# A change to a kernel

A Trainium2 kernel in raw Bass. Each change is traced through the code before it is run; then its result is given, and at the end why.

## The inputs

From the reference program:

~~~python
D_MODEL = 1024
BATCH = 1
SEQ = 256
DEPTH = 2
GRID_W = 64
CTX_LEN = 256
N_MIXERS = 3
N_MOD = 9
D_FF = 2816
MACARON_W = 0.5
NORM_EPS = 1e-6
NEG_INF = -1e9
DA_HEADS = 8
DA_HEAD_DIM = 64
DA_Q_BLOCK = 128
ROPE_BASE = 10000.0
ROPE_PAIRS = DA_HEAD_DIM // 4
NA_HEADS = 16
NA_HEAD_DIM = D_MODEL // NA_HEADS
NA_ROWS = 8
NA_COLS = 16
RW_HEAD = 64
RW_HEADS = D_MODEL // RW_HEAD
RW_DECAY_LORA = 64
RW_AAA_LORA = 64
RW_GATE_LORA = 160
RW_LN_EPS = 64e-5
RMS_EPS = 1e-6
Q_BLOCK = 128
MLA_HEADS = 4
MLA_NOPE = 64
MLA_ROPE = 32
MLA_V = 64
MLA_Q_LORA = 256
MLA_KV_LORA = 128
MLA_WIDTH = MLA_HEADS * MLA_V
ROPE_THETA = 10000.0
GDN_HEADS = 4
GDN_DK = 128
GDN_DV = 128
GDN_CONV = 4
GDN_CHUNK = 64
GDN_WIDTH = GDN_HEADS * GDN_DV
MOBA_HEADS = 4
MOBA_DH = 64
MOBA_BLOCK = 256
MOBA_TOPK = 3
MOBA_WIDTH = MOBA_HEADS * MOBA_DH
T5_BUCKETS = 32
T5_MAX_DIST = 2048
MIX_WIDTH = MLA_WIDTH + GDN_WIDTH + MOBA_WIDTH
IN_COLS = sum(IN_SIZES)
_drawn_inputs = setup_inputs
def setup_inputs(seed=0):
    out = dict(first_inputs(seed))
    for name, value in second_inputs(seed + 1).items():
        if name != "x":
            out[name + "_2"] = value
    return out
def setup_inputs(seed=0):
    import zlib
    import numpy as np
    out = dict(_drawn_inputs(seed))
    spreads = {}
    factors = {'da_subln_g': 3.15,
     'na_rpb': 5.884,
     'norm_w_2': 6.126,
     'mla_q_norm_2': 8.0,
     'mla_kv_norm_2': 8.0,
     'gdn_norm_w_2': 8.0,
     't5_table_2': 3.663,
     'final_norm_w_2': 2.808}
    for name, (base, spread) in spreads.items():
        noise = np.random.default_rng([zlib.crc32(name.encode()), seed]).standard_normal(out[name].shape)
        drawn = base * np.exp(spread * noise) if base else spread * noise
        out[name] = __import__('jax').numpy.asarray(drawn.astype(out[name].dtype))
    for name, factor in factors.items():
        out[name] = (out[name] * factor).astype(out[name].dtype)
    return out
~~~

## The kernel

This version passes the check below. Parts that the changes do not touch are left out, as marked.

~~~python
from contextlib import ExitStack, contextmanager
import numpy as np
import concourse.bass as bass
from concourse import mybir
F32 = mybir.dt.float32
F32R = mybir.dt.float32r
ALU = mybir.AluOpType
ACT = mybir.ActivationFunctionType
AX = mybir.AxisListType
P = 128
D = 1024
DC = D // P
CTX, SEQ = 256, 256
T = CTX + SEQ
TT = T // P
LAYERS = 2
# ... lines 17 to 69 left out
    tok = np.arange(SEQ)
# ... lines 71 to 108 left out
STAT_W = 112
# ... lines 110 to 113 left out
    def up(self, k=1):
        self.n += k
        return self.now()
# ... lines 117 to 122 left out
    def take(self):
        bank = self.first + self.n % self.count
        free = self.n // self.count
        if self.turn is not None:
            free = self.turn + free
        return bank, self.up(), free
# ... lines 129 to 131 left out
        before = [t.n for t, _ in tallies]
# ... lines 133 to 144 left out
def build(nc, A, out, const, tab_dram, rows_dram):
    with ExitStack() as ctx:
        def sb(name, shape):
            return ctx.enter_context(nc.sbuf_tensor(name, shape, F32))
        def sem(name):
            return ctx.enter_context(nc.semaphore(name))
        banks = ctx.enter_context(nc.psum_tensor("banks", [P, 8, 512], F32))
        psum = [banks[:, b, :] for b in range(8)]
        hT = sb("hT", [P, DC, T])
# ... lines 154 to 159 left out
        yT = sb("yT", [P, DC, T])
# ... lines 161 to 164 left out
        vec = sb("vec", [P, 4, P])
# ... lines 166 to 171 left out
        stat = sb("stat", [P, 2, 32])
# ... lines 173 to 209 left out
        bigc = big[:, :].rearrange("p (c t) -> p c t", t=T)
# ... lines 211 to 217 left out
        stage = yT[:, :, :].rearrange("p a b -> p (a b)").rearrange("p (m n) -> p m n", n=D)
# ... lines 219 to 267 left out
        V_C, V_CC, V_NW = 96, 104, 112
        V_FIN, V_SUB, V_Q, V_KV, V_GN = 72, 80, 81, 85, 87
# ... lines 270 to 300 left out
        out_done = sem("out_done")
        gemm_full = sem("gemm_full")
        gemm_free = [sem(f"gemm_free{b}") for b in range(4)]
        small_full = sem("small_full")
# ... lines 305 to 307 left out
        vec_step = sem("vec_step")
        act_step = sem("act_step")
        t5_set = sem("t5_set")
        h_ready = sem("h_ready")
# ... lines 312 to 315 left out
        sq_ready = sem("sq_ready")
        var_ready = sem("var_ready")
# ... lines 318 to 339 left out
        hb_free = [sem(f"hb_free{b}") for b in range(8)]
        hw_full = sem("hw_full")
# ... lines 342 to 378 left out
        hprob_ready = sem("hprob_ready")
        hprobT_ready = sem("hprobT_ready")
        y_taken = sem("y_taken")
        y_scaled = sem("y_scaled")
        v_hyb = sem("v_hyb")
# ... lines 384 to 390 stand in the diff
        p_ready = sem("p_ready")
        v_ready = sem("v_ready")
        on_ready = sem("on_ready")
        block = ctx.enter_context(nc.Block())
        def da_items():
            for h in range(8):
                for t in range(TT):
                    nk = CTX if t < CTX // P else T
                    yield dict(
                        q=[bigc[64 * j:64 * j + 64, h, t * P:t * P + P] for j in range(2)],
                        k=[bigc[64 * j:64 * j + 64, 8 + h, 0:nk] for j in range(2)], nk=nk, scale=0.125,
                        v=[vtok[:, kt, h * P:h * P + P] for kt in range(nk // P)], rows=(0, P), cols=t * P)
        def na_items():
            for p in range(NA_H // 2):
                for t in range(SEQ // P):
                    yield dict(
                        q=[bigc[64 * j:64 * j + 64, p, CTX + t * P:CTX + t * P + P] for j in range(2)],
                        k=[bigc[64 * j:64 * j + 64, 8 + p, :] for j in range(2)], pair=p, tile=t,
# ... lines 409 to 426 left out
        HY_BLOCKS = [5, 7, 6, 14, 4, 3, 0, 11, 1, 9, 8, 2, 15, 13, 12, 10]
# ... lines 428 to 462 left out
        def hy_products():
            plan, uses, full = {}, [0] * 8, dict.fromkeys("wg", 0)
            def take(key, kind, taken, counted=1):
                full[kind] += counted
                plan[key] = (taken, [uses[b] for b in taken], full[kind])
                for b in taken:
                    uses[b] += 1
            for l in range(LAYERS):
                for tok, taken in HY_PE_BANKS:
                    if tok[0] == "W":
                        b = HY_BLOCKS.index(tok[1])
                        if b == 0:
                            take((l, "W", tok[1]), "w", [0, 1])
                            take((l, "W", HY_BLOCKS[1]), "w", [2])
                        elif tok[2] == 0:
                            take((l, "W", tok[1]), "w", [(b + 1) % 2])
                    elif tok[0] == "O":
# ... lines 480 to 487 stand in the diff
        HP, HB_USES = hy_products()
        FIN_BANKS = ((0, 1), (7, 2))
        HY_DIAGS = [tok for tok in HY_DVE if tok[0] in ("Di", "Md", "Fd")]
        HY_STATS = [tok for tok in HY_DVE if tok[0] in ("St", "Ms", "Fs")]
        def hy_diag(tok):
            a = {"Di": lambda g, p: (8 * g + 4 * p, 4), "Md": lambda p: (16 + 2 * p, 2), "Fd": lambda p: (24 + 4 * p, 4)}[tok[0]](*tok[1:])
            return (*a, diags[HY_DIAGS.index(tok) % 2])
        HALF_W = STAT_W // 2
# ... lines 496 to 520 left out
            def take(key, bank=None, counted=1):
                nonlocal full, turn
                full += counted
                if bank is None:
                    bank = turn % 2
                    turn += 1
                plan[key] = (bank, uses[bank], full)
                uses[bank] += 1
# ... lines 529 to 545 left out
        GA, GA_USES = da_products()
# ... lines 547 to 563 left out
        NG, NG_USES = na_products()
# ... lines 565 to 587 left out
        def _(sp):
            sp.dma_start(cst[:, 0:FIRST_TABLES], const[:, 0:FIRST_TABLES]).then_inc(const_in, 16)
            def ada_piece(m):
                n, s = HEAD_PIECE[m], HEAD_SLOT[m]
                sp.dma_start(adaw[s], ada_cols[0][:, :, n * ADA_N:(n + 1) * ADA_N]).then_inc(ada_in[s], 16)
            sp.dma_start(stage[:, 0:2, :], A["ctx"][0].rearrange("(m p) n -> p m n", p=P)).then_inc(x_in, 16)
            sp.dma_start(stage[:, 2:4, :], A["x"][0].rearrange("(m p) n -> p m n", p=P)).then_inc(x_in, 16)
            ada_piece(0)
            nblk = Tally()
            def block_in(s, pairs):
                b = nblk.now()
                if not isinstance(b, int) or b >= 2:
                    sp.wait_ge(w_lo, b - 1)
                nblk.up()
                for dst, src in pairs:
                    sp.dma_start(dst, src).then_inc(w_in[s], 16)
            def stream(n, parts):
# ... lines 605 to 609 left out
                if nblk.n == 0:
# ... lines 611 to 614 left out
                    sp.wait_ge(ada_full, 1)
                    ada_piece(4)
                    sp.dma_start(cst[:, FIRST_TABLES:], const[:, FIRST_TABLES:]).then_inc(tables_in, 16)
# ... lines 618 to 637 left out
            for st in run:
# ... lines 639 to 648 left out
                elif st == "da":
                    sp.wait_ge(line_ready, 1)
                    sp.dma_start(tab_dram, tline).then_inc(line_out, 16)
# ... lines 652 to 655 left out
                elif st == "na":
                    w = A["na_w_in"][0].rearrange("(k p) n -> p k n", p=P)
                    base = A["na_rpb"][0, 0, 0, 0:1]
                    def tables(hh, ts=range(2)):
                        for t in ts:
                            into = rawb_in[hh] if hh or t else rawb_first
                            for rr in range(2):
# ... lines 663 to 665 left out
                                sp.dma_start(rawb[t][hh][64 * rr:64 * rr + 64], src).then_inc(into, 16)
                    for b in range(12):
                        block_in(b % 2, columns(w, DC, 256, (D, 0, 2 * D)[b % 3])(b % 2, b // 3))
                        if b == 2:
                            sp.wait_ge(u_ready, U_BEFORE_NA - 2 * DC + 4)
                            tables(0, [0])
                        elif b == 3:
                            sp.wait_ge(u_ready, U_BEFORE_NA)
# ... lines 674 to 676 left out
                        elif b == 9:
                            sp.wait_ge(bias_ready, 2 * HH // 2 - 1)
                            sp.wait_ge(line_out, 16)
                            src = bass.AP(tensor=tab_dram.tensor, offset=tab_dram.offset, ap=[[1, P], [TAB, 5], [1, SEQ]])
                            sp.dma_start(brev[:, :, :], src).then_inc(brev_in, 16)
                    stream(4, columns(A[st + "_w_out"][0].rearrange("(k p) n -> p k n", p=P), DC, 256))
                elif st.startswith("hy"):
                    l = int(st[2])
                    w = A["w_in_2"][l].rearrange("(k p) n -> p k n", p=P)
                    for n, blk in enumerate(HY_BLOCKS):
# ... lines 687 to 692 left out
                        if n == 1:
                            if l == 0:
                                sp.wait_ge(on_ready, 16)
                            else:
                                sp.wait_ge(u_ready, U_BEFORE_HY1)
                            sp.dma_start(wuq, A["mla_w_uq_2"][l].rearrange("(a p) n -> p a n", p=P)).then_inc(mla_in, 16)
                            sp.dma_start(wukv, A["mla_w_ukv_2"][l]).then_inc(mla_in, 16)
                    w = A["w_out_2"][l].rearrange("(k p) n -> p k n", p=P)
# ... lines 701 to 710 stand in the diff
            a = rootR[:, j, t:t + 1]
            return bass.AP(tensor=a.tensor, offset=a.offset, ap=[a.ap[0], [0, P]])
        def wide(ap, m):
            return bass.AP(tensor=ap.tensor, offset=ap.offset, ap=[ap.ap[0], ap.ap[1], [0, m]])
        def shape_of(st):
            return (CTX, [1]) if st in ("ffn11", "na") else (0, [0, 1])
        def triple(st, k):
            return ring3[:, 0 if k == 0 else 1 + k % 2] if st.startswith("ffn") else bigc[:, 3 * k:3 * k + 3, :]
        SUB = {"ffn00": (0, 0), "da": (0, 1), "ffn01": (0, 2), "ffn10": (1, 0), "na": (1, 1), "ffn11": (1, 2)}
        ident, flip, ones, upto = c("ident"), c("flip"), c("ones"), c("upto")
        STEPS = MLA_QK ** -0.5
        @block.tensor
        def _(pe):
            gemm, small, opsum = Banks(0, 4), Banks(4, 2), Banks(6, 2)
            tl = {k: Tally() for k in ("u", "g", "w", "sq", "sum", "diag", "qkv", "v", "probn", "probT", "bias", "on",
                                       "vh", "aa", "ada", "adat", "p", "sq2", "half")}
            mm = nc.tensor.matmul
# ... lines 728 to 765 left out
            def sbank():
                return bank(small, small_free)
            def stats(groups, nt):
                o = sbank()
                for g, parts in enumerate(groups):
                    for t in range(nt):
                        for k, a in enumerate(parts):
                            ins = mm(o[:, g * nt + t:g * nt + t + STAT_W], a[:, t * P:t * P + P], ones[:, 0:STAT_W],
                                     start=(k == 0), stop=(k == len(parts) - 1))
                ins.then_inc(small_full, 1)
# ... lines 776 to 782 left out
            def own_stats():
                o = sbank()
                for k in (4, 5, 6, 7, None):
                    if k is None:
                        pe.wait_ge(sum_ready, tl["sum"].up())
                    else:
                        pe.wait_ge(sq_ready, k + 1)
# ... lines 790 to 794 left out
                ins.then_inc(small_full, 1)
# ... lines 796 to 816 left out
                        unit(0, 2)
                        ada_turn()
                        for e in range(1, 4):
                            unit(e, 2)
                return ins
            def first_sums():
# ... lines 823 to 830 stand in the diff
                spread(SEQ)
            def postnorm(st, c0):
                total, last8 = triple(st, 0), triple(st, DC - 1)
                l, sub = SUB[st]
                assert gemm.n % gemm.count == 0
                def column_sums(b, src, by, first=True, last=True):
                    for t in range((T - c0) // P):
                        a = c0 + t * P
                        ins = mm(psum[b][:, t * P:t * P + STAT_W], src[:, a:a + P], by(a // CTX),
                                 start=first and t == 0, stop=last and t == (T - c0) // P - 1)
                    return ins
                def all_ones(s):
                    return ones[:, 0:STAT_W]
                def one_and_gate2(s):
                    return wide(gate2[:, s, :], HALF_W)
                def gate(s):
                    return wide(coefG[:, 3 * l + sub, DC - 1, s:s + 1], STAT_W)
# ... lines 848 to 852 left out
                pe.wait_ge(sq_ready, tl["sq"].up(DC))
# ... lines 854 to 869 left out
            def product3(o, parts):
                for n, (a, b, wait) in enumerate(parts):
                    if wait is not None:
                        pe.wait_ge(*wait)
                    ins = product_step(o, a, b, n == 0, n == len(parts) - 1)
                return ins
# ... lines 876 to 914 left out
            def da_heads():
# ... lines 916 to 919 left out
                def ga(*key):
                    slot, before, _ = GA[key]
# ... lines 922 to 931 left out
                for n in DA_STEPS:
# ... lines 933 to 965 left out
                    if h is not None:
                        pe.wait_ge(sq_ready, tl["sq"].up())
# ... lines 968 to 1016 left out
            def na_heads():
# ... lines 1018 to 1021 left out
                def unit_bank(m):
                    slot, before, _ = NG["unit", m]
# ... lines 1024 to 1034 left out
                for m in NA_STEPS:
                    g, i = da_unit(m)
                    n, j = divmod(m, 2)
                    if m == NA_TURN:
                        slot, before, _ = NG["turn", m]
# ... lines 1040 to 1103 left out
            def hybrid(l):
# ... lines 1105 to 1112 left out
                def take(*key):
                    taken, uses, _ = HP[(l, *key)]
                    for b, n in zip(taken, uses):
                        if n:
                            pe.wait_ge(hb_free[b], n)
                    return psum[taken[0]]
# ... lines 1119 to 1128 left out
                for tok in HY_PE:
                    kind, *at_ = tok
                    if kind == "W":
# ... lines 1132 to 1134 left out
                        if b == 0:
# ... lines 1136 to 1146 left out
                            ins.then_inc(hw_full, 1)
# ... lines 1148 to 1169 left out
                        if j or width <= P:
                            ins.then_inc(hw_full, 1)
# ... lines 1172 to 1187 left out
                    elif kind in ("Di", "Fd"):
                        _, _, d = hy_diag(tok)
                        pe.wait_ge(hd_ready, l * len(HY_DIAGS) + HY_DIAGS.index(tok) + 1)
                        o = take(*tok)
                        mm(o, ones, d, start=True, stop=True).then_inc(hg_full, 1)
# ... lines 1193 to 1199 left out
                    elif kind == "Cu":
                        pe.wait_ge(gate_set, l + 1)
                        o = take(*tok)
                        mm(o[:, 0:GN], upto, gs[:, 9, :], start=True, stop=True).then_inc(hg_full, 1)
# ... lines 1204 to 1231 left out
                    elif kind == "P":
# ... lines 1233 to 1239 left out
                        taken = HP[(l, *tok)][0]
# ... lines 1241 to 1286 left out
                    elif kind == "Md":
                        _, _, d = hy_diag(tok)
                        pe.wait_ge(hd_ready, l * len(HY_DIAGS) + HY_DIAGS.index(tok) + 1)
                        o = take(*tok)
                        mm(o[:, 0:SEQ], ones, d[:, 0:SEQ], start=True, stop=True).then_inc(hg_full, 1)
# ... lines 1292 to 1312 left out
                    elif kind == "Mv":
# ... lines 1314 to 1317 left out
                        mm(o, ckv[:, t * P:t * P + P], wukv[:, :], start=True, stop=True).then_inc(hg_full, 1)
# ... lines 1319 to 1359 left out
                    elif kind == "Av":
# ... lines 1361 to 1368 left out
                        for kt in range(t + 1):
                            for j in range(2):
                                ins = mm(o[64 * j:64 * j + 64, 0:P], it["v"][j][kt], hprobT[:, i % 2, j, kt, :],
                                         start=(kt == 0), stop=(kt == t))
                        ins.then_inc(hg_full, 1)
                    elif kind == "O":
                        b, j = at_
                        cols = slice(j * P, j * P + P)
                        if b == 0:
                            if j == 0:
                                w["out"] = weights(0, DC, 256)
                                w["two"] = [take("O", 0, c_) for c_ in range(2)]
                            pe.wait_ge(u_ready, u0 + DC + count(0, HY_DVE, "V", 2 * j))
                            for k in (2 * j, 2 * j + 1):
                                for c_ in range(2):
                                    ins = product_step(w["two"][c_][:, 0:SEQ], both(w["out"], k, slice(c_ * P, c_ * P + P)),
                                                       both(u2, k, slice(CTX, T)), k == 0, k == DC - 1)
                            if j == 3:
                                ins.then_inc(hw_full, 1)
# ... lines 1388 to 1397 stand in the diff
            pe.wait_ge(x_in, 32)
            for k in range(DC):
                if k == 4:
                    pe.wait_ge(vec_in, 16 * 12)
                    o = sbank()
                    for j, r in enumerate((128, 89, 72, 96)):
                        ins = nc.tensor.transpose(o[:, j * P:j * P + r], vraw[0:r, j, :], ident[0:r, 0:r])
                    ins.then_inc(small_full, 1)
                b, _, _ = gemm.take()
                if k >= 4:
                    pe.wait_ge(h_ready, k - 3)
                o = psum[b]
                for t in range(TT):
                    ins = nc.tensor.transpose(o[:, t * P:t * P + P], stage[:, t, k * P:k * P + P], ident)
# ... lines 1412 to 1419 left out
            for st in run:
                c0, streams = shape_of(st)
                if st.startswith("ffn"):
# ... lines 1423 to 1450 left out
                    for part, kc in enumerate((F0, FC - F0)):
# ... lines 1452 to 1459 left out
                        if st == run[0] and part == 1:
# ... lines 1461 to 1464 left out
                            mm(o[0:5, 0:TAB], t5w[:, :], c("hot")[0:33, :], start=True, stop=True).then_inc(small_full, 1)
# ... lines 1466 to 1483 left out
            def final_turn(b):
                pe.wait_ge(fin_in, b + 1)
                for t in range(2):
                    bank_ = FIN_BANKS[b // 2][t]
                    if b % 2 == 0:
                        pe.wait_ge(hb_free[bank_], HB_USES[bank_])
# ... lines 1490 to 1501 left out
        def _(act):
# ... lines 1503 to 1506 left out
            def do(ins, *signals):
                ins.then_inc(act_step, 1)
                act.wait_ge(act_step, own.up())
                for s in signals:
                    act.sem_inc(s, 1)
            A_ = nc.scalar.activation
            def product(pool=None):
                pool = pool or gemm
                b, full, _ = pool.take()
                act.wait_ge(gemm_full if pool is gemm else small_full, full)
                return psum[b], (gemm_free if pool is gemm else small_free)[b - pool.first]
# ... lines 1518 to 1535 left out
            def squares(ks):
                for k in ks:
                    act.wait_ge(h_ready, tl["h"].up())
                    A_(sqx[:, k, :], hT[:, k, :], ACT.Square).then_inc(sq_ready, 1)
            def scaled(l, sub, k, streams, src=None, *free):
                for s in streams:
                    a = slice(s * CTX, s * CTX + SEQ)
                    e = slice((s - streams[0]) * CTX, (s - streams[0]) * CTX + SEQ)
                    do(A_(yT[:, k, a], yT[:, k, a] if src is None else src[:, e], ACT.Copy,
                          scale=coefG[:, 3 * l + sub, k, s:s + 1]), *([*free, gy_ready] if s == streams[-1] else []))
# ... lines 1546 to 1592 left out
            def split_head(k, c0):
                act.wait_ge(head_ready, tl["head"].up())
                A_(uR[:, 0, k, c0:T], bigc[:, k, c0:T], ACT.Copy).then_inc(uh_ready, 1)
            def da_heads():
# ... lines 1597 to 1600 left out
                for n in DA_STEPS:
# ... lines 1602 to 1611 left out
                    if i is not None:
                        slot, _, full = GA["unit", n]
# ... lines 1614 to 1646 left out
            def na_heads():
                negm0, probn0, pv0 = tl["negm"].n, tl["probn"].n, tl["pv"].n
                for m in NA_STEPS:
# ... lines 1650 to 1659 left out
                    if i is not None:
                        slot, _, full = NG["unit", m]
# ... lines 1662 to 1685 left out
                    for p in range(8):
                        if m == max(24 + p, 4 * p + 6):
                            split_head(p, CTX)
# ... lines 1689 to 1691 left out
            def hybrid(l):
                for k in range(DC):
                    act.wait_ge(n_ready, tl["n"].up())
                    A_(uR[:, 0, k, CTX:T], yT[:, k, CTX:T], ACT.Copy).then_inc(uh_ready, 1)
                act.wait_ge(v_hyb, tl["vh"].up())
                items = list(hy_items())
                def product(full_sem, *key):
                    taken, _, full = HP[(l, *key)]
                    act.wait_ge(full_sem, full)
                    return psum[taken[0]], hb_free[taken[0]]
                def by_head(o):
                    return o.rearrange("p (a n) -> p a n", n=P)
                for tok in HY_ACT:
# ... lines 1705 to 1711 stand in the diff
                        else:
                            lead_next()
                    elif kind == "We":
                        n = at_[0]
                        o, free = product(hw_full, "W", n)
                        frees = [free]
                        o3 = o.rearrange("p (a n) -> p a n", a=2)
                        if n == HY_BLOCKS[0]:
                            o3, frees = banks[:, 0:2, 0:SEQ], [hb_free[0], hb_free[1]]
                        if 3 <= n <= 8:
                            k0 = 2 * (n - 3)
                            do(A_(convin[:, k0:k0 + 2, PAD:PAD + SEQ], o3, ACT.Copy))
                            for k in range(2):
                                a = (l * CONV + CONV - 1) * 12 + k0 + k
                                do(A_(cvo[:, k0 + k, :], o3[:, k, :], ACT.Copy, scale=vec[:, 3, a:a + 1]),
                                   *([*frees, we_done] if k else []))
                        elif n == 0:
                            do(A_(cq, o3, ACT.Copy), free, we_done)
                        elif n == 1:
                            do(A_(ckv, o[:, 0:SEQ], ACT.Copy), free)
                            act.wait_ge(hg_full, HP[l, "St", 0][2])
                            do(A_(half[:, 0, :], cq, ACT.Square))
                            do(A_(half[:, 1, 0:SEQ], ckv, ACT.Square), we_done)
# ... lines 1735 to 1794 left out
                    elif kind == "Mq":
                        p = at_[0]
                        o, free = product(hg_full, *tok)
                        do(A_(mq[0:MLA_QK, 2 * p:2 * p + 2, :], o[0:MLA_QK, :].rearrange("p (a n) -> p a n", a=2), ACT.Copy,
                              scale=STEPS), free, mq_ready)
                    elif kind == "Mk":
                        p = at_[0]
                        o, free = product(hg_full, *tok)
                        do(A_(mk[0:NOPE, 2 * p:2 * p + 2, :], o[0:NOPE, :].rearrange("p (a n) -> p a n", a=2), ACT.Copy),
                           free, mk_ready)
                    elif kind == "Mv":
                        t = at_[0]
                        o, free = product(hg_full, *tok)
                        do(A_(mv[:, t, :].rearrange("p (h n) -> p h n", h=4),
                              o.rearrange("p (h n) -> p h n", h=4)[:, :, NOPE:P], ACT.Copy), free, mv_ready)
                    elif kind == "As":
# ... lines 1811 to 1813 left out
                        if i >= 2:
                            act.wait_ge(hg_full, HP[l, "At", i - 2][2])
# ... lines 1816 to 1819 left out
                    elif kind == "At":
                        i = at_[0]
                        nt = items[i]["tile"] + 1
                        if i >= 2:
                            act.wait_ge(hg_full, HP[l, "Av", i - 2][2])
                        o, free = product(hg_full, *tok)
                        do(A_(hprobT[:, i % 2, :, 0:nt, :], o.rearrange("p (h a n) -> p h a n", h=2, n=P)[:, :, 0:nt, :], ACT.Copy),
# ... lines 1827 to 1832 stand in the diff
                    elif kind == "U":
                        k = at_[0]
                        act.wait_ge(hw_full, HP[l, "W", HY_BLOCKS[-1]][2])
                        if k == 0:
                            act.wait_ge(y_taken, last(l, HY_DVE, *[("Y", i) for i in range(4)]))
                        elif k == 6:
# ... lines 1839 to 1841 left out
                        A_(uR[:, 0, k:k + 2, CTX:T], yc[:, k:k + 2, :], ACT.Copy).then_inc(uh_ready, 1)
            rows = [(0, 0, A["norm_g"].rearrange("l g (c p) -> (l g c) p", p=P)),
# ... lines 1844 to 1848 left out
                    (1, V_FIN, A["final_norm_w_2"].rearrange("(c p) -> c p", p=P)),
# ... lines 1850 to 1881 left out
            for st in run:
# ... lines 1883 to 1893 left out
                if st.startswith("ffn"):
                    w = T - c0
                    one = "p (a n) -> p a n"
                    for part, kc in enumerate((F0, FC - F0)):
# ... lines 1898 to 1900 left out
                        def gate_pair(i, first, last):
                            for s in range(2):
                                o, _ = product()
# ... lines 1904 to 1917 left out
                        with repeat(act, kc // 2 - sum(alone), (gemm, 4), (own, 6 + len(ada)), (tl["g"], 2), (tl["gm"], 2),
                                    (tl["w0"], 32), (tl["w1"], 32), (tl["split"], 2), *ada) as i:
                            ada_load(carries, n0, i)
                            for s in range(2):
                                o, _ = product()
# ... lines 1923 to 1970 left out
                elif st in ("da", "na"):
# ... lines 1972 to 1975 left out
                    for k in range(DC):
# ... lines 1977 to 1981 left out
                        A_(triple(st, k)[:, 0, c0:T], o[:, 0:T - c0], ACT.Square).then_inc(sq_ready, 1)
                        if k == DC - 1:
                            do(A_(yT[:, k, c0:T], o[:, 0:T - c0], ACT.Copy), free, y_copied)
                            lead_columns()
                        else:
                            scaled_and_squares(st, l, sub, k, streams, c0, o, free)
                    last_scaled(l, sub, streams)
                elif st.startswith("hy"):
                    hybrid(int(st[2]))
# ... lines 1991 to 1997 stand in the diff
            def root(n, a=0):
                pool.wait_ge(var_ready, var.up())
                nc.gpsimd.tensor_tensor(stat[:, 1, a:a + n], stat[:, 0, a:a + n], rep(lams[:, 7:8], n)[:, :, 0],
                                        ALU.pow).then_inc(root_ready, 1)
            root(TT, 4)
            for st in run:
# ... lines 2004 to 2007 left out
                if st in SUB:
                    c0 = CTX if st == "na" else c0
# ... lines 2010 to 2020 left out
            pool.wait_ge(var_ready, var.up())
# ... lines 2022 to 2024 left out
        def _(dve):
# ... lines 2026 to 2030 left out
            def do(ins, *signals):
                ins.then_inc(vec_step, 1)
                dve.wait_ge(vec_step, own.up())
                for s in signals:
                    dve.sem_inc(s, 1)
            def product(pool=None):
                pool = pool or gemm
                b, full, _ = pool.take()
                dve.wait_ge(gemm_full if pool is gemm else small_full, full)
                return psum[b], (gemm_free if pool is gemm else small_free)[b - pool.first]
# ... lines 2041 to 2049 left out
            def coef_in(l, sub, ks=slice(0, DC)):
                m = mod[:, l, (3 * sub + 1) * DC:(3 * sub + 2) * DC, :]
                do(stt(coefA[:, 3 * l + sub, ks], m[:, ks], 1.0, wide(v_norm(l, 2 * sub)[:, ks], 2), ALU.add, ALU.mult))
            def coef_out(l, sub):
                m = mod[:, l]
                do(stt(coefG[:, 3 * l + sub], m[:, (3 * sub + 2) * DC:(3 * sub + 3) * DC, :], 1.0 if sub == 1 else 0.5,
                       wide(v_norm(l, 2 * sub + 1), 2)))
            def two_parts(a, nt):
                do(V.tensor_copy(rootR[:, 0, 0:nt], stat[:, 1, a:a + nt]))
                do(V.tensor_tensor(rootR[:, 1, 0:nt], stat[:, 1, a:a + nt], rootR[:, 0, 0:nt].bitcast(F32), ALU.subtract), diag_ready)
            def stt(out_, in0, scalar, in1, op0=ALU.mult, op1=ALU.mult):
                return V.scalar_tensor_tensor(out=out_, in0=in0, scalar=scalar, in1=in1, op0=op0, op1=op1)
            def squares_sum():
                for k in range(1, 4):
                    dve.wait_ge(sq_ready, k + 1)
                    do(V.tensor_tensor(normsum, sqx[:, 0, :] if k == 1 else normsum, sqx[:, k, :], ALU.add))
                tl["sq"].up(DC)
                dve.sem_inc(sum_ready, 1)
            def own_variance():
                o, free = product(small)
                do(V.tensor_scalar(stat[:, 0, 4:4 + TT], o.rearrange("p (t n) -> p t n", n=P)[:, :, 0], 1.0 / D, EPS,
                                   ALU.mult, ALU.add), free, var_ready)
            def pair_variance():
# ... lines 2073 to 2079 stand in the diff
            def norm(to, c0, streams, k, rs):
                if to in SUB:
                    V.tensor_tensor(yT[:, k, c0:T], hT[:, k, c0:T], rs[:, 0:T - c0], ALU.mult).then_inc(n_ready, 1)
                else:
                    scale = vec[:, 0, V_NW + int(to[2]) * DC + k:V_NW + int(to[2]) * DC + k + 1]
                    stt(yT[:, k, CTX:T], hT[:, k, CTX:T], scale, rs[:, CTX - c0:T - c0]).then_inc(n_ready, 1)
            def low(to, streams, k):
                a = slice(CTX * streams[0], T)
# ... lines 2088 to 2090 left out
                V.tensor_tensor(uR[:, 1, k, a], yT[:, k, a], uR[:, 0, k, a].bitcast(F32),
                                ALU.subtract).then_inc(u_ready, len(streams))
            def head_norm(to):
                rs, free = product(small)
                b = tl["split"].n + 1
                def plain(k):
                    do(V.tensor_tensor(yT[:, k, :], hT[:, k, :], rs, ALU.mult))
# ... lines 2098 to 2152 left out
            def residual(st, c0, streams, chunk, to):
# ... lines 2154 to 2231 left out
                def scale(k):
                    if k == DC - 1:
                        dve.wait_ge(gy_ready, tl["gy"].up())
                    V.tensor_tensor(yT[:, k, c0:T], yT[:, k, c0:T], r[:, 0:T - c0], ALU.mult).then_inc(vec_step, 1)
                    scaled.append(own.up())
                def add(k):
                    dve.wait_ge(vec_step, scaled[k])
                    V.tensor_tensor(hT[:, k, c0:T], hT[:, k, c0:T], yT[:, k, c0:T], ALU.add).then_inc(vec_step, 1)
# ... lines 2240 to 2270 left out
            def da_heads():
                items = list(da_items())
                exp0, pv0 = tl["exp"].n, tl["pv"].n
                for n in DA_STEPS:
# ... lines 2275 to 2292 left out
                    if h is not None:
                        slot, _, full = GA["spread", h]
# ... lines 2295 to 2304 left out
                    if i is not None:
                        if i >= 4:
                            slot, _, full = GA["unit", n]
# ... lines 2308 to 2310 left out
                        if j is not None:
                            slot, _, full = GA["rot", n]
# ... lines 2313 to 2320 left out
                    if h is not None:
                        slot, _, full = GA["stats", h]
# ... lines 2323 to 2336 left out
            def na_heads():
# ... lines 2338 to 2356 left out
                for m in NA_STEPS:
# ... lines 2358 to 2381 left out
                    if i is not None:
                        if i >= 4:
                            slot, _, full = NG["unit", m]
# ... lines 2385 to 2401 left out
            def hybrid(l):
# ... lines 2403 to 2415 left out
                def product(full_sem, *key):
                    taken, _, full = HP[(l, *key)]
                    dve.wait_ge(full_sem, full)
                    return psum[taken[0]], hb_free[taken[0]]
# ... lines 2420 to 2428 left out
                def statistics(o, free, means):
# ... lines 2430 to 2432 left out
                    dve.sem_inc(var_ready, 1)
                for tok in HY_DVE:
# ... lines 2435 to 2458 left out
                    elif kind in ("Di", "Fd", "Md"):
# ... lines 2460 to 2462 left out
                        if n >= 2:
                            dve.wait_ge(hg_full, HP[(l, *HY_DIAGS[n - 2])][2])
# ... lines 2465 to 2528 left out
                    elif kind == "Lm":
# ... lines 2530 to 2533 left out
                        else:
                            dve.wait_ge(hg_full, HP[l, "L", m - 1, t][2])
                        do(V.tensor_tensor(LmT[:, a, :], LT[:, a, :], level(m), ALU.mult), lm_ready)
                    elif kind == "P":
                        m, t = at_
                        a = slice(4 * t, 4 * t + 4)
                        taken, _, full = HP[(l, *tok)]
# ... lines 2541 to 2587 left out
                    elif kind == "As":
                        i = at_[0]
                        b, nk = i % 2, items[i]["nk"]
                        o, _ = product(hg_full, *tok)
# ... lines 2592 to 2607 left out
                    elif kind == "V":
                        k = at_[0]
                        dve.wait_ge(uh_ready, tl["uh"].up())
                        V.tensor_tensor(uR[:, 1, k:k + 2, CTX:T], yc[:, k:k + 2, :],
                                        uR[:, 0, k:k + 2, CTX:T].bitcast(F32), ALU.subtract).then_inc(u_ready, 1)
                    elif kind == "Ss":
                        b = at_[0]
                        dve.wait_ge(sq_ready, tl["sq"].up(4 if b == 1 else 2))
                        do(V.tensor_tensor(two(normsum), two(normsum), yT[:, 2 * b:2 * b + 2, CTX:T], ALU.add))
                        if b == 2:
                            tl["sq"].up(2)
                            dve.sem_inc(sum_ready, 1)
# ... lines 2620 to 2635 stand in the diff
            do(V.memset(lams[:, 7:8], -0.5))
            do(V.memset(gate2[:, :, 0], 1.0))
            do(V.memset(t5w[0:32, 4:5], 0.0))
            do(V.memset(t5w[32:33, :], 1.0), t5_set)
            small.up()
            for k in range(DC):
                o, _ = product()
                copy = V.tensor_copy(hT[:, k, :], o[:, :])
                if k < DC - 1:
                    copy.then_inc(h_ready, 1)
                else:
                    do(copy, h_ready)
# ... lines 2648 to 2652 left out
            for l in range(LAYERS):
                do(V.tensor_copy(mod[:, l], wide(vec[:, 1 + l, 0:N_MOD * DC], 2)))
# ... lines 2655 to 2662 left out
            for st in run:
# ... lines 2664 to 2667 left out
                if st.startswith("ffn"):
# ... lines 2669 to 2671 left out
                    for part, kc in enumerate((F0, FC - F0)):
                        ada = [(tl["ada"], 1)] if st in ADA_STAGES else []
                        alone = [c0 > 0 and part == 0, c0 > 0]
                        def gate_pair(i, first, last):
                            for s in range(2):
                                _, free_a = product()
# ... lines 2678 to 2693 left out
                        with repeat(dve, kc // 2 - sum(alone), (gemm, 4), (own, 6 + len(ada)), (tl["silu"], 2), (tl["gh"], 2),
                                    (tl["split"], 2), *ada) as i:
                            for s in range(2):
                                if s and ada:
                                    ada_add()
                                _, free_a = product()
# ... lines 2700 to 2731 left out
                    def add(k):
# ... lines 2733 to 2784 left out
~~~

## The check

Each version is built for the chip and then run in the instruction-level simulator with its race detector on. The run must end, and the outputs must be finite and agree with the reference within bounds. A version can fail by a data race, a semaphore race, a deadlock, NaN or inf, wrong values, a read of memory that it has not written, or a refusal by the build. The simulator fills memory that was never written with NaN and refuses most reads of bytes that still belong to an earlier tile.

## Change 1, to the kernel above

~~~diff
--- before.py
+++ after.py
@@ -384,7 +384,6 @@
         fin_in = sem("fin_in")
         fin_turned = sem("fin_turned")
         last_root = sem("last_root")
-        rows_act = sem("rows_act")
         rows_dve = sem("rows_dve")
         sum_ready = sem("sum_ready")
         sq2_ready = sem("sq2_ready")
@@ -480,8 +479,10 @@
                         if tok[1] == 0 and tok[2] == 0:
                             for j in range(2):
                                 take((l, "O", 0, j), "w", [j], j)
+                        elif tok[1] == 3:
+                            take((l, *tok), "w", [(6, 3)[tok[2]]])
                         elif tok[1] and tok[2] == 0:
-                            take((l, "O", tok[1]), "w", [(2, 3, 6)[tok[1] - 1]])
+                            take((l, "O", tok[1]), "w", [1 + tok[1]])
                     else:
                         take((l, *tok), "g", taken, len(taken))
             return plan, uses
@@ -701,10 +702,9 @@
                     for b in range(4):
                         block_in(b % 2, columns(w, DC, 256)(b % 2, b))
             for t in range(2):
-                sp.wait_ge(rows_act, t + 1)
                 sp.wait_ge(rows_dve, t + 1)
-                sp.dma_start(out[0].rearrange("(m p) n -> p m n", p=P)[:, t, :], stage[:, t, :]).then_inc(out_done, 16)
-            sp.wait_ge(out_done, 32)
+                sp.dma_start(out[0].rearrange("(m p) n -> p m n", p=P)[:, t, 512:D], stage[:, t, 512:D]).then_inc(out_done, 16)
+            sp.wait_ge(out_done, 64)
         def rep(ap, m):
             return bass.AP(tensor=ap.tensor, offset=ap.offset, ap=[ap.ap[0], [0, m], ap.ap[1]])
         def column(j, t):
@@ -823,8 +823,15 @@
                 pe.wait_ge(sum_ready, tl["sum"].up())
                 stats([[normsum[:, 0:SEQ], normsum[:, SEQ:2 * SEQ]]], SEQ // P)
             def last_sums():
-                pe.wait_ge(sq_ready, tl["sq"].up(DC))
-                stats([[yT[:, DC - 2, CTX:T], yT[:, DC - 1, CTX:T]]], SEQ // P)
+                o, n = sbank(), tl["sq"].n
+                tl["sq"].up(DC)
+                for k in range(DC - 2, DC):
+                    pe.wait_ge(sq_ready, n + k + 1)
+                    for t in range(SEQ // P):
+                        a = CTX + t * P
+                        ins = mm(o[:, t * P:t * P + STAT_W], yT[:, k, a:a + P], ones[:, 0:STAT_W],
+                                 start=k == DC - 2 and t == 0, stop=k == DC - 1 and t == SEQ // P - 1)
+                ins.then_inc(small_full, 1)
             def prenorm():
                 first_sums()
                 last_sums()
@@ -1388,10 +1395,14 @@
                             continue
                         if j == 0:
                             w["out"] = weights(b % 2, DC, 256)
-                            w["o"] = take("O", b)
-                        ins = product3(w["o"][:, j * SEQ:j * SEQ + SEQ],
+                            if b < 3:
+                                w["o"] = take("O", b)
+                        if b == 3:
+                            w["o"] = take(*tok)
+                        a = j * SEQ if b < 3 else 0
+                        ins = product3(w["o"][:, a:a + SEQ],
                                        [(both(w["out"], k, cols), both(u2, k, slice(CTX, T)), None) for k in range(DC)])
-                        if j:
+                        if j or b == 3:
                             ins.then_inc(hw_full, 1)
             tl["g"].up(2)
             pe.wait_ge(const_in, 16)
@@ -1705,7 +1716,7 @@
                     kind, *at_ = tok
                     if kind == "Ld":
                         b = at_[0]
-                        key = ("W", HY_BLOCKS[b]) if b < 16 else ("O", 0, 1) if b == 16 else ("O", b - 16)
+                        key = ("W", HY_BLOCKS[b]) if b < 16 else ("O", b - 16, 1) if b in (16, 19) else ("O", b - 16)
                         act.wait_ge(hw_full, HP[(l, *key)][2])
                         if b == 0:
                             lead_halves()
@@ -1827,6 +1838,11 @@
                            free, hprobT_ready)
                     elif kind == "Sq":
                         b = at_[0]
+                        if b == 3:
+                            for k in range(2 * b, 2 * b + 2):
+                                act.wait_ge(h_ready, tl["h"].up())
+                                do(A_(yT[:, k, CTX:T], hT[:, k, CTX:T], ACT.Square), sq_ready)
+                            continue
                         act.wait_ge(h_ready, tl["h"].up(2))
                         pair = normsum[:, :].rearrange("p (a n) -> p a n", a=2) if b == 0 else yT[:, 2 * b:2 * b + 2, CTX:T]
                         do(A_(pair, hT[:, 2 * b:2 * b + 2, CTX:T], ACT.Square), sq_ready, sq_ready)
@@ -1991,7 +2007,8 @@
             act.wait_ge(last_root, 1)
             act.wait_ge(fin_turned, 1)
             for t in range(2):
-                do(A_(stage[:, t, 0:512], psum[FIN_BANKS[0][t]], ACT.Copy, scale=stat[:, 1, 6 + t:7 + t]), rows_act)
+                do(A_(stage[:, t, 0:512], psum[FIN_BANKS[0][t]], ACT.Copy, scale=stat[:, 1, 6 + t:7 + t]))
+                act.dma_start(out[0].rearrange("(m p) n -> p m n", p=P)[:, t, 0:512], stage[:, t, 0:512]).then_inc(out_done, 16)
         @block.gpsimd
         def _(pool):
             var = Tally()
@@ -2073,7 +2090,8 @@
                 o, free = product(small)
                 do(V.tensor_scalar(stat[:, 0, 8:10], o[:, 0:2], 1.0 / D, EPS, ALU.mult, ALU.add), free)
                 o, free = product(small)
-                do(stt(stat[:, 0, 6:8], o[:, 0:2], 1.0 / D, stat[:, 0, 8:10], ALU.mult, ALU.add), free, var_ready)
+                do(stt(stat[:, 0, 6:8], o[:, 0:SEQ].rearrange("p (t n) -> p t n", n=P)[:, :, 0], 1.0 / D, stat[:, 0, 8:10],
+                       ALU.mult, ALU.add), free, var_ready)
             def own_parts(c0):
                 dve.wait_ge(root_ready, tl["root"].up())
                 two_parts(4 + c0 // P, (T - c0) // P)
@@ -2620,16 +2638,25 @@
                     elif kind == "Oe":
                         b = at_[0]
                         x = hT[:, 2 * b:2 * b + 2, CTX:T]
-                        if b == 0:
+                        def weighted(k):
+                            if l == LAYERS - 1:
+                                do(V.tensor_scalar(bigc[:, k, CTX:T], hT[:, k, CTX:T], vec[:, 1, V_FIN + k:V_FIN + k + 1], None,
+                                                   ALU.mult))
+                        if b == 3:
+                            for j in range(2):
+                                k = 2 * b + j
+                                o, free = product(hw_full, "O", b, j)
+                                do(V.tensor_tensor(hT[:, k, CTX:T], hT[:, k, CTX:T], o[:, 0:SEQ], ALU.add), free, h_ready)
+                                weighted(k)
+                        elif b == 0:
                             dve.wait_ge(hw_full, HP[l, "O", 0, 1][2])
                             do(V.tensor_tensor(x, x, banks[:, 0:2, 0:SEQ], ALU.add), hb_free[0], hb_free[1], h_ready, h_ready)
                         else:
                             o, free = product(hw_full, "O", b)
                             do(V.tensor_tensor(x, x, two(o), ALU.add), free, h_ready, h_ready)
+                        for k in (2 * b, 2 * b + 1) if b < 3 else ():
+                            weighted(k)
                         if l == LAYERS - 1:
-                            for k in (2 * b, 2 * b + 1):
-                                do(V.tensor_scalar(bigc[:, k, CTX:T], hT[:, k, CTX:T], vec[:, 1, V_FIN + k:V_FIN + k + 1], None,
-                                                   ALU.mult))
                             dve.sem_inc(fin_in, 1)
             dve.sem_inc(g_ready, 2)
             do(V.memset(sc[:, :, :], 0.0), sc_zero)
~~~

### Trace

1. The hunks, in order.
   - The semaphore `rows_act` is dropped.
   - `hy_products`: ("O",3,0) takes bank 6 and ("O",3,1) takes bank 3, each counted in "w". O 1 and O 2 take `1 + tok[1]`, banks 2 and 3.
   - SP output: only columns 512:D of each `stage` row, and the final wait becomes 64.
   - `last_sums`: one PSUM bank, four matmuls, column blocks at 0 and 128, waits on `sq_ready` per k.
   - PE "O": block 3 takes a bank and signals `hw_full` for each j.
   - ACT "Ld": the key for b=19 becomes ("O",3,1).
   - ACT "Sq" 3: one square per chunk, each with its own `h_ready` wait and `sq_ready` signal.
   - ACT end: the output DMA for columns 0:512 is issued from ACT onto `out_done`.
   - `pair_variance`: the second product reads columns 0 and 128.
   - DVE "Oe" 3: one add per chunk, with `weighted(k)` factored out.

2. `rows_act`. The printed uses were the SP wait and the ACT signal, and both are gone. SP still waits `rows_dve` t+1 before reading `stage[:, t, 512:D]`. ACT writes columns 0:512 of each row. The DVE writer of 512:D is left out. SP no longer reads the ACT half, so the wait it lost has no reader left.

3. ACT's DMA. `do(...)` issues the activation with `then_inc(act_step, 1)` and waits for `act_step`, so the activation has completed before `act.dma_start` reads `stage[:, t, 0:512]`. On the next trip the activation writes `stage[:, 1, ...]`, bytes the DMA in flight does not read. The Trainium skill's DMA page allows plain copies from ACT, and asks for the full increment before data counts as landed. Four DMAs of 16 give 64, and `sp.wait_ge(out_done, 64)` can be met only by all four. No intermediate value is waited on, so mixing two queues on one semaphore is harmless here. The destinations are disjoint column halves.

4. Plan counts in `hy_products`. For ("O",0,0) the first arm takes keys ("O",0,0) with count 0 and ("O",0,1) with count 1. For ("O",0,1..3), `tok[1] == 3` is false and `tok[1] and ...` is 0, so nothing is taken. O 1 at j=0 gets bank 2, O 2 bank 3, and at j=1 nothing. ("O",3,0) gets bank 6 and ("O",3,1) bank 3, each adding 1. PE increments `hw_full` once for O 0 (at j=3), once each for O 1 and O 2 (`if j`), and twice for O 3 (`if j or b == 3`). The total is 5 planned and 5 signalled per layer.

5. Key names. PE for b=3 uses `take(*tok)` = ("O",3,j); DVE uses `product(hw_full, "O", b, j)`. ACT's Ld has b=16 → ("O",0,1), 17 → ("O",1), 18 → ("O",2), 19 → ("O",3,1). All exist, and ("O",3) is no longer asked for in the printed lines.

6. Bank 3 reuse. Does PE overwrite O 2 before it is read? `take` on PE waits `hb_free[3]` for all earlier uses, O 2 included. That count is raised by DVE Oe 2 through `do(..., free, ...)`, after the add has completed. Oe 3 raises `hb_free[6]` and then `hb_free[3]`, one per planned use, so layer 1 inherits right counts. `FIN_BANKS` are 0, 1, 7 and 2, whose `HB_USES` did not change.

7. Could the new wait close a cycle? O(3,1) on PE now needs Oe 2 on DVE. Oe 2 needs `hw_full` for O 2, earlier on PE. If DVE runs Ss 1 before Oe 2, it also needs Sq 1 on ACT, which needs Oe 1. ACT's Ld 19 waits for O(3,1). A cycle would require Ld 19 ahead of Sq 1 in HY_ACT, with Ss 1 ahead of Oe 2 in HY_DVE. Both lists are left out. In the natural order Ld 19 follows Sq 1, and no cycle appears in printed lines. This stays the one open place.

8. `product3` slices. For b=3, `a` = 0, and each j has its own bank and starts its own group at k=0. DVE reads bank 6 while PE writes bank 3, which are different banks, so the collision rule is not met. DVE reads `o[:, 0:SEQ]`, exactly what PE wrote.

9. Oe 3 against Sq 3. j=0 adds into `hT[:, 6]`, then raises `hb_free[6]` and `h_ready`; j=1 does the same for chunk 7. Two increments match the two `tl["h"].up()` calls. ACT reads `hT[:, 6]` while DVE writes `hT[:, 7]`: disjoint. `weighted(6)` only reads `hT[:, 6]`, so it may overlap ACT's read.

10. Earlier writes. `weighted(6)` now writes `bigc[:, 6, CTX:T]` while O(3,1) may still run, and Sq 3 writes `yT[:, 6, CTX:T]` in the same window. O(3,1) reads `w["out"]` and `u2` at CTX:T. `weighted(0..5)` already ran beside later O products. No printed line places `u2` in `big` or `yT`; the weight buffer's placement is left out. DVE's Ss 2 reads `yT[:, 4:6]`, not 6. The operands are SBUF fp32 with a `[P,1]` scalar and are legal.

11. `sq_ready` counts. Sq 0, 1 and 2 give 2 each (6) and Sq 3 gives 1+1, in all 8. Let n be the count before. `last_sums` waits n+7 before reading `yT[:, 6]` and n+8 before chunk 7. The seventh increment follows the square of chunk 6, since each `do` waits for completion before its `sem_inc`. Ss waits reach n+4 and n+6 as before, then `up(2)`.

12. `last_sums` accumulation. k=6, t=0 has `start` and clears the bits of the bank; it writes columns 0..111. k=6, t=1 has no start and writes 128..239, where the bits are clear, so it overwrites. k=7 finds the bits set in both blocks and adds. The PSUM page states this per-element behaviour; each output spans 128 partitions, so all quadrants were cleared. 112 < 128 keeps the blocks apart. `column_sums` has the same shape of flags. Putting `start` on k=6, t=1 would have lost t=0's sum, and the code avoids it.

13. `pair_variance`. The first product still reads `o[:, 0:2]`, as `stats` in `first_sums` lays column t at t. The second takes `o[:, 0:SEQ]` as (2,128) at column 0: columns 0 and 128, both written by the ones product. The shape [128,2] matches `stat[:, 0, 8:10]`. Only one PSUM tensor input is used.

14. Early bank claim. `sbank()` now precedes the `sq_ready` waits, and the first write follows n+7. That still lies behind Oe 3's first add on DVE and Sq 2 on ACT, so hybrid evacuations of banks 4 and 5 come earlier in those queues, each waited for by `do`. The `small_free` value waited for belongs to older uses, not to this pair.

15. Weighing. Counts, banks and accumulation flags all balance. The riskiest new access is O(3,1) writing bank 3 after O 2, closed by `pe.wait_ge(hb_free[b], n)`. What remains is the unseen order of Ld 19 against Sq 1, and unseen aliasing of `bigc[:, 6]`. A pass is the forecast, with deadlock as the leading alternative.

Verdict before the run: it passes the check (chance of passing: 82 in 100).

### Result

The version passed the check. It also gave the right result on a Trainium2 chip.

## Why change 1 passed

A near version failed with a data race:

~~~text
PsumBankConflict: PSUM bank conflict (core 0): DVE READ(banks) and the earlier PE WRITE(banks) both use PSUM bank 6, partitions 0-31, and nothing orders them: the earlier instruction is PE instruction #11643 and engine DVE is only synchronized with PE instructions through #11619.
Prior Instruction I-9873 :  PE Matmult out=[dt.float32@banks_set+3328:[[4096, 128], [1, 256]]] in=[dt.float32r@uR_set+3840:[[8192, 128], [1, 256]], dt.float32r@wl_set+3968:[[4096, 128], [1, 128]]] start_tensor_calc=False stop_tensor_calc=True tile_size=(128, 128) tile_position=(0, 0)  update:S[hw_full]++1
[cut]
~~~

From that version to this one (the hunks that bear on the fault; one other is left out):

~~~diff
--- before.py
+++ after.py
@@ -480,6 +480,8 @@
                             for j in range(2):
                                 take((l, "O", 0, j), "w", [j], j)
+                        elif tok[1] == 3:
+                            take((l, *tok), "w", [(6, 3)[tok[2]]])
                         elif tok[1] and tok[2] == 0:
-                            take((l, "O", tok[1]), "w", [(2, 3, 6)[tok[1] - 1]], 1 + (tok[1] == 3))
+                            take((l, "O", tok[1]), "w", [1 + tok[1]])
                     else:
                         take((l, *tok), "g", taken, len(taken))
@@ -1394,6 +1396,10 @@
                         if j == 0:
                             w["out"] = weights(b % 2, DC, 256)
-                            w["o"] = take("O", b)
-                        ins = product3(w["o"][:, j * SEQ:j * SEQ + SEQ],
+                            if b < 3:
+                                w["o"] = take("O", b)
+                        if b == 3:
+                            w["o"] = take(*tok)
+                        a = j * SEQ if b < 3 else 0
+                        ins = product3(w["o"][:, a:a + SEQ],
                                        [(both(w["out"], k, cols), both(u2, k, slice(CTX, T)), None) for k in range(DC)])
                         if j or b == 3:
@@ -2638,10 +2644,8 @@
                                                    ALU.mult))
                         if b == 3:
-                            taken, _, full = HP[l, "O", b]
                             for j in range(2):
                                 k = 2 * b + j
-                                dve.wait_ge(hw_full, full - 1 + j)
-                                do(V.tensor_tensor(hT[:, k, CTX:T], hT[:, k, CTX:T], psum[taken[0]][:, j * SEQ:j * SEQ + SEQ],
-                                                   ALU.add), h_ready, *([hb_free[taken[0]]] if j else []))
+                                o, free = product(hw_full, "O", b, j)
+                                do(V.tensor_tensor(hT[:, k, CTX:T], hT[:, k, CTX:T], o[:, 0:SEQ], ALU.add), free, h_ready)
                                 weighted(k)
                         elif b == 0:
~~~

The riskiest place is the last output block. DVE now adds chunk 6 while PE still computes chunk 7. It holds because `take((l, *tok), "w", [(6, 3)[tok[2]]])` gives the two halves banks 6 and 3, and `if b == 3: w["o"] = take(*tok)` makes PE use them. DVE reads `o[:, 0:SEQ]` of bank 6 while PE writes bank 3. Reuse of bank 3 after O 2 is held by `pe.wait_ge(hb_free[b], n)`.

The near version kept both halves in bank 6 and let DVE start on the first with `dve.wait_ge(hw_full, full - 1 + j)`. The PE write named starts at 3328 = 6·512 + 256, the second half, and carries the `hw_full` update. DVE was synchronized only through #11619. The last write is #11643, 24 instructions later, which likely spans that half's eight steps. The columns were disjoint, but the bank and partitions 0-31 were shared.

The deciding rule is in the Trainium skill's PSUM page and the message: two engines may not access one bank and quadrant unordered, even at disjoint columns. The kernel before the change also kept both halves in bank 6. There the signal came only under `if j:`, and DVE did one add after it.

The trace in hindsight. The forecast was right. Step 8 decided it: each half has its own bank, so the read of bank 6 and the write of bank 3 do not meet. Step 6 closed the reuse of bank 3, and step 4 the count of five per layer.



Step 7 left the order of the left-out lists open; the run ended, so no such cycle exists. Step 10 rested on the unseen place of `u2` and the weight buffer, and step 14 on the unseen use of banks 4 and 5; no race was reported there. Step 2 left the DVE writer of 512:D unseen.

To carry over. When a consumer is changed to start on part of a PSUM result while PE still writes the rest, check that the parts lie in different banks (or quadrants), not merely in different columns. Then check that the added bank's previous reader is waited for.
